# A change to a kernel

A Trainium2 kernel in Tile. Each change is traced through the code before it is run; then its result is given, and at the end why.

## The inputs

From the reference program:

~~~python
D_MODEL = 2048
BATCH = 1
SEQ = 256
DEPTH = 2
HEAD_DIM = 128
N_RET_HEADS = 6
N_ATT_HEADS = 6
N_GMLP_GROUPS = 4
RET_WIDTH = N_RET_HEADS * HEAD_DIM
ATT_WIDTH = N_ATT_HEADS * HEAD_DIM
GMLP_WIDTH = N_GMLP_GROUPS * HEAD_DIM
MIX_WIDTH = RET_WIDTH + ATT_WIDTH + GMLP_WIDTH
IN_SPLITS = (RET_WIDTH, RET_WIDTH, RET_WIDTH, RET_WIDTH,
             ATT_WIDTH, ATT_WIDTH, ATT_WIDTH,
             GMLP_WIDTH, GMLP_WIDTH)
IN_WIDTH = sum(IN_SPLITS)
RET_CHUNK = 128
ATT_BLOCK = 128
GMLP_CHUNK = 128
DILATED_PATTERNS = ((128, 1), (512, 4), (2048, 16))
D_FF = 5632
CONV_WIDTH = 3
ROPE_BASE = 10000.0
EPS = 1e-6
NEG_INF = -1e30
kernel_name = "hybrid_retention_dilated_gmlp_trunk"
_first_inputs = setup_inputs
_narrow_inputs = setup_inputs
~~~

The reference program's inputs, by name, type and shape:

~~~text
x: float32 [1, 256, 2048]
norm1_w: float32 [2, 2048]
w_in: float32 [2, 2048, 6400]
ret_norm_w: float32 [2, 768]
att_norm_w: float32 [2, 768]
gmlp_ln_w: float32 [2, 512]
gmlp_ws: float32 [2, 4, 128, 128]
gmlp_bs: float32 [2, 4, 128]
gmlp_out_w: float32 [2, 512]
w_out: float32 [2, 2048, 2048]
norm2_w: float32 [2, 2048]
w_up: float32 [2, 2048, 11264]
conv_w: float32 [2, 3, 11264]
conv_b: float32 [2, 11264]
w_down: float32 [2, 5632, 2048]
final_norm_w: float32 [2048]
~~~

## The kernel

This version passes the check below.

~~~python
from collections import deque
import concourse.bass as bass
import concourse.tile as tile
from concourse import mybir
from concourse.masks import make_identity
import concourse._compat as _compat
def _warn_once_fixed(msg, *args, **kwargs):
    kwargs.pop("level", None)
_compat.warn_once_per_call_stack = _warn_once_fixed
_compat.log.warn_once_per_call_stack = _warn_once_fixed
try:
    bass.log.warn_once_per_call_stack = _warn_once_fixed
except Exception:
    pass
F32 = mybir.dt.float32
F32R = mybir.dt.float32r
AF = mybir.ActivationFunctionType
ALU = mybir.AluOpType
AX = mybir.AxisListType
P = 128
D = 2048
S = 256
DEPTH = 2
H = 6
G = 4
DFF = 5632
NK = D // P
INW = 6400
UPW = 2 * DFF
NF = DFF // P
EPS = 1e-6
SCALE = P ** -0.5
RQ, RK, RV, RG, AQ, AK, AV, GU, GV = 0, 768, 1536, 2304, 3072, 3840, 4608, 5376, 5888
PIECE = 1024
PPC = 1
RAW = 5
CHUNK = PIECE * PPC
TOTAL = DEPTH * (D * INW + D * D + D * UPW + DFF * D) // P
NCHUNK = TOTAL // CHUNK
SLACK = 64
PLACES = ((32, 0), (0, 32))
LAYER_PIECES = TOTAL // PIECE // DEPTH
QK_PIECES = 2 * H * D // PIECE
AV_PIECES = H * D // PIECE
REST_PIECES = (2 * H + 2 * G) * D // PIECE
APART = 4
WARM = 7
FFN_PARTS = ((0, 16), (16, 32), (32, 44))
C_N1 = 0
C_N2 = C_N1 + DEPTH * NK
C_MIX = C_N2 + DEPTH * NK
C_FN = C_MIX + DEPTH * NK
C_BS = C_FN + NK
C_CONV = C_BS + DEPTH * G
NPAR = C_CONV + DEPTH * 88 * 4
K_LC = 0
K_RM = K_LC + 384
K_COS = K_RM + H * 256
K_SIN = K_COS + 256
NCST = K_SIN + 256
MIX_ROWS = [768 + i * P for i in range(6)] + [1536 + i * P for i in range(4)] + [i * P for i in range(6)]
Q_ATT, Q_GM, Q_RET = 0, 6, 10
def token_major(p):
    p %= LAYER_PIECES
    a, b = QK_PIECES + AV_PIECES, 2 * QK_PIECES + AV_PIECES
    return QK_PIECES <= p < a or b <= p < b + REST_PIECES
class Weights:
    def __init__(self, nc, stream, raw, hp, lp, ahead, step):
        self.nc, self.stream, self.raw, self.hp, self.lp = nc, stream, raw, hp, lp
        self.ahead, self.step = ahead, step
        self.plan = []
        self.pos = 0
        self.loaded = {}
        self.nload = 0
        self.parts = {}
        self.nsplit = 0
        self.npieces = TOTAL // PIECE
        self.stirred = False
        self.moved = 0
    def place(self, p):
        other = self.stirred and p - self.moved >= APART
        if other:
            self.stirred, self.moved = False, p
        a = PLACES[token_major(p)][other]
        return slice(a, a + PIECE)
    def load(self, upto):
        while self.nload < min(upto, NCHUNK):
            c = self.nload
            t = self.raw.tile([P, CHUNK], F32, name=f"raw{c}", tag="raw")
            self.nc.sync.dma_start(t, self.stream[c])
            self.loaded[c] = t
            self.nload += 1
    def first(self, c, *between):
        t = self.raw.tile([P, CHUNK], F32, name=f"raw{c}", tag="raw")
        for i, load in enumerate(between):
            load()
            sl = slice(i * CHUNK // 2, (i + 1) * CHUNK // 2)
            self.nc.sync.dma_start(t[:, sl], self.stream[c][:, sl])
        self.loaded[c] = t
        self.nload += 1
    def split_hi(self, p, halves=(0, 1)):
        c = p // PPC
        self.load(c + 1)
        src = self.loaded[c][:, (p % PPC) * PIECE : (p % PPC + 1) * PIECE]
        if p not in self.parts:
            at = self.place(p)
            hi = self.hp.tile([P, PIECE + SLACK], F32R, name=f"hi{p}", tag="hi")
            lo = self.lp.tile([P, PIECE + SLACK], F32R, name=f"lo{p}", tag="lo")
            self.parts[p] = (hi[:, at], lo[:, at], src)
        hi = self.parts[p][0]
        for h in self._halves(p, halves):
            self.nc.scalar.activation(hi[:, h], src[:, h], AF.Copy)
    def _halves(self, p, halves):
        if len(halves) == 2 and p:
            return [slice(0, PIECE)]
        return [slice(i * PIECE // 2, (i + 1) * PIECE // 2) for i in halves]
    def split_lo(self, p, halves=(0, 1)):
        hi, lo, src = self.parts[p]
        for h in self._halves(p, halves):
            self.nc.vector.tensor_tensor(lo[:, h], src[:, h], hi[:, h].bitcast(F32), op=ALU.subtract)
        if p % PPC == PPC - 1 and 1 in halves:
            self.loaded.pop(p // PPC)
            if p >= 2:
                self.load(p // PPC + RAW + 1)
    def take(self, mat, l, row, col, width):
        p, off = divmod(self.pos, PIECE)
        if off == 0:
            new = list(range(self.nsplit, min(p + (self.ahead if p >= 8 else 2 if p else 1) + 1, self.npieces)))
            self.nsplit += len(new)
            if p < 8:
                for q in new:
                    self.split_hi(q)
                    self.split_lo(q)
                self.step(0)
                self.step(1)
            else:
                self.step(0)
                self.step(1)
                for q in new:
                    self.split_hi(q)
                    self.split_lo(q)
            self.parts.pop(p - 1, None)
        assert off + width <= PIECE
        self.plan.append((mat, l, row, col, width))
        self.pos += width
        hi, lo, _ = self.parts[p]
        return hi[:, off : off + width], lo[:, off : off + width]
def trunk_kernel(tc, x0, xt, stream, par, cst, wst, lnw, out):
    from contextlib import ExitStack
    nc = tc.nc
    V, A, T, GP = nc.vector, nc.scalar, nc.tensor, nc.gpsimd
    ctx = ExitStack()
    with ctx:
        E = ctx.enter_context
        def pool(name, bufs=1):
            return E(tc.tile_pool(name=name, bufs=bufs))
        cp, xp, pp, qp = pool("cst"), pool("xres"), pool("px"), pool("qx")
        wk, fw = pool("mix"), pool("ffn")
        raw, hp, lp = pool("raw", RAW), pool("hi", 4), pool("lo", 4)
        ps = E(tc.tile_pool(name="ps", bufs=4, space=bass.MemoryType.PSUM))
        E(tc.manual_schedule())
        ev, bg = deque(), deque()
        WIDTH = 3
        fast = [False]
        def advance(q, n):
            for g in list(q)[:n]:
                try:
                    next(g)
                except StopIteration:
                    q.remove(g)
        def step(part):
            if part == 0:
                advance(ev, len(ev))
            else:
                if fast[0]:
                    advance(ev, len(ev))
                advance(bg, WIDTH)
        def until(cond):
            n = 0
            while not cond():
                n += 1
                assert n < 100
                step(0)
                step(1)
        def run(g):
            ev.append(g)
        W = Weights(nc, stream, raw, hp, lp, 3, step)
        live = [0]
        def matmul(*args, **kw):
            W.stirred = True
            T.matmul(*args, **kw)
        def transpose(*args):
            W.stirred = True
            T.transpose(*args)
        def mm():
            until(lambda: live[0] < 4)
            live[0] += 1
            return ps.tile([P, 512], F32, name="mm", tag="mm")
        def mt():
            return mm()[:, 0:S]
        def mx():
            return ps.tile([P, 512], F32, name="mx", tag="mx")
        ones = cp.tile([P, P], F32, name="ones")
        GP.memset(ones, 1.0)
        prm = cp.tile([P, NPAR], F32, name="prm")
        warm = cp.tile([P, 2], F32, name="warm")
        GP.memset(warm, 0.0)
        A.activation(warm, warm, AF.Copy)
        first = xp.tile([P, NK + 4 * S], F32, name="xg0", tag="xg0")
        XG = [first[:, NK:]] + [xp.tile([P, 4 * S], F32, name=f"xg{i}", tag=f"xg{i}") for i in range(1, 4)]
        X = [XG[j // 4][:, (j % 4) * S : (j % 4 + 1) * S] for j in range(NK)]
        h = NK + 2 * S
        W.first(0, lambda: nc.sync.dma_start(first[:, 0:h], x0[:, 0:h]), lambda: nc.sync.dma_start(first[:, h:], x0[:, h:]))
        W.load(2)
        nc.sync.dma_start(XG[1], xt[1])
        W.load(4)
        nc.sync.dma_start(XG[2], xt[2])
        nc.sync.dma_start(XG[3], xt[3])
        cs = cp.tile([P, NCST], F32, name="cs")
        ident = cp.tile([P, P], F32, name="ident")
        make_identity(nc, ident)
        mhalf = cp.tile([P, 12], F32, name="mhalf")
        GP.memset(mhalf, -0.5)
        hs_bufs = [cp.tile([P, S + 2], F32, name=f"hs{i}") for i in range(4)]
        for t in hs_bufs:
            GP.memset(t[:, 0:2], 0.0)
        LC = cs[:, K_LC : K_LC + 384]
        COS = cs[:, K_COS : K_COS + 256]
        SIN = cs[:, K_SIN : K_SIN + 256]
        t = mx()
        for _ in range(WARM):
            T.matmul(t[:, 0:P], ones, ones, start=True, stop=True)
        PX = [None] * NK
        QX = [None] * NK
        norm = {"n": 0}
        def pow_mhalf(dst, src, n, k):
            V.tensor_scalar(src, src, 1.0 / k, EPS, op0=ALU.mult, op1=ALU.add)
            GP.tensor_tensor(dst, src, mhalf[:, :n], op=ALU.pow)
        def split_hi(dst, src, w):
            A.activation(dst[:, 0:S], src, AF.Copy, scale=w)
        def split_lo(dst, src, w):
            V.scalar_tensor_tensor(dst[:, S : 2 * S], src, w, dst[:, 0:S].bitcast(F32),
                                   op0=ALU.mult, op1=ALU.subtract)
        def operand(j, wcol):
            w = first[:, j : j + 1] if wcol == C_N1 else prm[:, wcol + j : wcol + j + 1]
            p = pp.tile([P, 2 * S], F32R, name=f"p{j}", tag=f"p{j}")
            split_hi(p, X[j], w)
            yield
            split_lo(p, X[j], w)
            PX[j] = p
        def squares(j):
            if j == 0:
                norm["acc"] = cp.tile([P, S], F32, name="sqacc", tag="sqacc")
                norm["n"] = 0
                A.activation(norm["acc"], X[j], AF.Square)
            else:
                sq = temp()
                A.activation(sq, X[j], AF.Square)
                yield
                if j == NK - 1:
                    norm["end"] = sq
                else:
                    V.tensor_tensor(norm["acc"], norm["acc"], sq, op=ALU.add)
            norm["n"] += 1
        def weighted(m):
            A.activation(X[m], X[m], AF.Copy, scale=prm[:, C_FN + m : C_FN + m + 1])
            yield
        def both(*gens):
            gens = list(gens)
            while gens:
                for g in list(gens):
                    try:
                        next(g)
                    except StopIteration:
                        gens.remove(g)
                if gens:
                    yield
        def finish_norm(rot, final=False):
            while norm["n"] < NK:
                yield
            for _ in range(0 if final else 4 if W.pos < 10 * PIECE else 2):
                yield
            t = mx()
            for j in range(2):
                for i, part in enumerate((norm["acc"], norm["end"])):
                    matmul(t[:, j : j + 1], part[:, j * P : (j + 1) * P], ones[:, 0:1], start=i == 0, stop=i == 1)
            ms = cp.tile([P, 2], F32, name="ms", tag="ms")
            rcol = cp.tile([P, 2], F32, name="rcol", tag="rcol")
            V.tensor_scalar(ms, t[:, 0:2], 1.0 / D, EPS, op0=ALU.mult, op1=ALU.add)
            GP.tensor_tensor(rcol, ms, mhalf[:, 0:2], op=ALU.pow)
            diag = cp.tile([P, S], F32, name="diag", tag="diag")
            for j in range(2):
                V.tensor_scalar(diag[:, j * P : (j + 1) * P], ident, rcol[:, j : j + 1], None, op0=ALU.mult)
            yield
            t = mx()
            matmul(t[:, 0:S], ones, diag, start=True, stop=True)
            if final:
                rbc = t[:, 0:S]
            else:
                rbc = cp.tile([P, S], F32, name="rbc", tag="rbc")
                A.activation(rbc, t[:, 0:S], AF.Copy)
            norm["col"], norm["bc"] = rcol, rbc
            norm["ready"] = True
            if rot:
                for _ in range(12):
                    yield
                c = wk.tile([P, S], F32, name="cosr", tag="cosr")
                s = wk.tile([P, S], F32, name="sinr", tag="sinr")
                V.tensor_tensor(c, COS, rbc, op=ALU.mult)
                V.tensor_tensor(s, SIN, rbc, op=ALU.mult)
                norm["cos"], norm["sin"] = c, s
        def proj_t(mat, l, rows, cols, opnd, evac, lead):
            n = len(rows)
            groups = [list(range(lead))] + [[m] for m in range(lead, len(cols))]
            for g in groups:
                fast[0] = lead > 0 and W.pos > 0 and (len(g) > 1 or g[0] == len(cols) - 1)
                acc = {m: mt() for m in g}
                ends = [n] if len(g) == 1 else [4, 8, n] if W.pos == 0 else [8, n]
                for k0, k1 in zip([0] + ends, ends):
                    for m in g:
                        for k in range(k0, k1):
                            x = opnd(k)
                            hi, lo = W.take(mat, l, rows[k], cols[m], P)
                            xh, xl = x[:, 0:S], x[:, S : 2 * S]
                            terms = ((hi, xh), (hi, xl), (lo, xh)) if l == 0 else ((hi, xh), (lo, xh), (hi, xl))
                            for i, (w, v) in enumerate(terms):
                                T.matmul(acc[m], w, v, start=k == 0 and i == 0, stop=k == n - 1 and i == 2)
                        if k == n - 1:
                            run(evac(m, acc[m]))
        def moved(acc):
            t = temp()
            A.activation(t, acc, AF.Copy)
            live[0] -= 1
            return t
        def scaled(acc, out):
            if norm["ready"]:
                V.tensor_tensor(out, acc, norm["bc"], op=ALU.mult)
                live[0] -= 1
            else:
                t = moved(acc)
                yield
                yield from normed()
                V.tensor_tensor(out, t, norm["bc"], op=ALU.mult)
        def normed():
            while not norm["ready"]:
                yield
        def temp():
            return fw.tile([P, S], F32, name="t", tag="t", bufs=4)
        def proj_n(mat, l, col, width, evac):
            acc = [mm(), mm()]
            for k in range(NK):
                x = PX[k]
                hi, lo = W.take(mat, l, k * P, col, width)
                halves = [slice(c, c + S) for c in range(0, width, S)]
                for j in range(2):
                    xh, xl = x[:, j * P : (j + 1) * P], x[:, S + j * P : S + (j + 1) * P]
                    for i, (v, w) in enumerate(((xh, hi), (xh, lo), (xl, hi))):
                        for c in halves:
                            T.matmul(acc[j][:, c], v, w[:, c], start=k == 0 and i == 0 and c.start == 0,
                                     stop=k == NK - 1 and i == 2, skip_group_check=True)
            for j in range(2):
                evac(j, acc[j][:, 0:width])
                live[0] -= 1
        def p_of(k):
            until(lambda: PX[k] is not None)
            return PX[k]
        def q_of(k):
            until(lambda: QX[k] is not None)
            return QX[k]
        def mixed_block(slot, l, src, c0):
            t = mx()
            for j in range(2):
                transpose(t[:, j * P : (j + 1) * P], src[j][:, c0 : c0 + P], ident)
            q = qp.tile([P, 2 * S], F32R, name=f"q{slot}", tag=f"q{slot}")
            w = prm[:, C_MIX + l * NK + slot : C_MIX + l * NK + slot + 1]
            yield
            split_hi(q, t[:, 0:S], w)
            split_lo(q, t[:, 0:S], w)
            QX[slot] = q
        def attention(h, qk, av, done):
            for _ in range(h if h < WIDTH else 0):
                yield
            t = mx()
            q, k = qk[h][:, 0:S], qk[h][:, S : 2 * S]
            matmul(t[:, 0:P], q[:, 0:P], k[:, 0:P], start=True, stop=True)
            matmul(t[:, P : 3 * P], q[:, P : 2 * P], k, start=True, stop=True)
            yield
            s = wk.tile([P, 384], F32, name="s", tag="s", bufs=3)
            V.scalar_tensor_tensor(s, t[:, 0:384], SCALE, LC, op0=ALU.mult, op1=ALU.add)
            nm = wk.tile([P, 2], F32, name="nm", tag="nm", bufs=3)
            V.tensor_reduce(nm[:, 0:1], s[:, 0:P], axis=AX.X, op=ALU.max, negate=True)
            V.tensor_reduce(nm[:, 1:2], s[:, P:384], axis=AX.X, op=ALU.max, negate=True)
            yield
            den = wk.tile([P, 2], F32, name="den", tag="den", bufs=3)
            A.activation(s[:, 0:P], s[:, 0:P], AF.Exp, bias=nm[:, 0:1], accum_out=den[:, 0:1])
            A.activation(s[:, P:384], s[:, P:384], AF.Exp, bias=nm[:, 1:2], accum_out=den[:, 1:2])
            yield
            V.reciprocal(den, den)
            t = mx()
            for i in range(3):
                transpose(t[:, i * P : (i + 1) * P], s[:, i * P : (i + 1) * P], ident)
            yield
            pt = wk.tile([P, 384], F32, name="pt", tag="pt", bufs=3)
            A.activation(pt, t[:, 0:384], AF.Copy)
            yield
            c = slice(h * P, (h + 1) * P)
            t = mx()
            matmul(t[:, 0:P], pt[:, 0:P], av[0][:, c], start=True, stop=True)
            matmul(t[:, P : 2 * P], pt[:, P : 2 * P], av[0][:, c], start=True, stop=False)
            matmul(t[:, P : 2 * P], pt[:, 2 * P : 384], av[1][:, c], start=False, stop=True)
            yield
            for j in range(2):
                A.activation(av[j][:, c], t[:, j * P : (j + 1) * P], AF.Copy, scale=den[:, j : j + 1])
            done.append(h)
        def attention_out(l, av, done):
            while len(done) < H:
                yield
            yield from row_norm(av, 768)
            for h in range(H):
                bg.append(mixed_block(Q_ATT + h, l, av, h * P))
        def row_norm(src, n):
            ss = wk.tile([P, 2], F32, name="ss", tag="ss", bufs=2)
            for j in range(2):
                junk = wk.tile([P, 768], F32, name="junk", tag="junk")
                A.activation(junk[:, 0:n], src[j][:, 0:n], AF.Square, accum_out=ss[:, j : j + 1])
            yield
            r = wk.tile([P, 2], F32, name="rr", tag="rr", bufs=2)
            pow_mhalf(r, ss, 2, n)
            yield
            for j in range(2):
                V.tensor_scalar(src[j][:, 0:n], src[j][:, 0:n], r[:, j : j + 1], None, op0=ALU.mult)
            yield
        def retention(h, qk, rv, scale):
            t = mx()
            q, k = qk[h][:, 0:S], qk[h][:, S : 2 * S]
            matmul(t[:, 0:S], k[:, 0:P], q, start=True, stop=True)
            matmul(t[:, S : S + P], k[:, P : 2 * P], q[:, P : 2 * P], start=True, stop=True)
            yield
            m = cs[:, K_RM + h * S : K_RM + (h + 1) * S]
            s = wk.tile([P, 384], F32, name="rs", tag="pt", bufs=3)
            V.tensor_tensor(s[:, 0:S], t[:, 0:S], m, op=ALU.mult)
            V.tensor_tensor(s[:, S : S + P], t[:, S : S + P], m[:, 0:P], op=ALU.mult)
            yield
            c = slice(h * P, (h + 1) * P)
            t = mx()
            matmul(t[:, 0:P], s[:, 0:P], rv[0][:, c], start=True, stop=True)
            matmul(t[:, P : 2 * P], s[:, P : 2 * P], rv[0][:, c], start=True, stop=False)
            matmul(t[:, P : 2 * P], s[:, 2 * P : 384], rv[1][:, c], start=False, stop=True)
            yield
            for j in range(2):
                V.tensor_copy(rv[j][:, c], t[:, j * P : (j + 1) * P])
            yield
            ss = wk.tile([P, 2], F32, name="rss", tag="rss", bufs=3)
            for j in range(2):
                junk = wk.tile([P, 768], F32, name="junk", tag="junk")
                A.activation(junk[:, 0:P], rv[j][:, c], AF.Square, accum_out=ss[:, j : j + 1])
            yield
            r = wk.tile([P, 2], F32, name=f"rr{h}", tag=f"rr{h}")
            pow_mhalf(r, ss, 2, P)
            yield
            scale[h] = r
        def ret_out(l, rv, rg, scale, h):
            while h not in scale:
                yield
            r = scale[h]
            c = slice(h * P, (h + 1) * P)
            for j in range(2):
                V.scalar_tensor_tensor(rv[j][:, c], rv[j][:, c], r[:, j : j + 1], rg[j][:, c],
                                       op0=ALU.mult, op1=ALU.mult)
            yield
            yield from mixed_block(Q_RET + h, l, rv, h * P)
        def gmlp_v(gv, vsum, lw, done):
            V.tensor_scalar(vsum, vsum, -1.0 / 512, None, op0=ALU.mult)
            for j in range(2):
                V.tensor_scalar(gv[j], gv[j], vsum[:, j : j + 1], None, op0=ALU.add)
            yield
            vs = wk.tile([P, 2], F32, name="vs", tag="vs")
            for j in range(2):
                junk = wk.tile([P, 768], F32, name="junk", tag="junk")
                A.activation(junk[:, 0:512], gv[j], AF.Square, accum_out=vs[:, j : j + 1])
            yield
            r = wk.tile([P, 2], F32, name="vr", tag="vr")
            pow_mhalf(r, vs, 2, 512)
            yield
            for j in range(2):
                V.scalar_tensor_tensor(gv[j], gv[j], r[:, j : j + 1], lw, op0=ALU.mult, op1=ALU.mult)
            yield
            done.append(0)
        def gmlp(l, gu, gv, ws, done):
            while not done:
                yield
            yield
            for j in range(2):
                t = mx()
                for g in range(G):
                    c = slice(g * P, (g + 1) * P)
                    matmul(t[:, c], ws[:, c], gv[j][:, c], start=True, stop=True)
                yield
                for g in range(G):
                    c = slice(g * P, (g + 1) * P)
                    b = C_BS + l * G + g
                    V.scalar_tensor_tensor(gu[j][:, c], t[:, c], prm[:, b : b + 1], gu[j][:, c],
                                           op0=ALU.add, op1=ALU.mult)
            yield from row_norm(gu, 512)
            for g in reversed(range(G)):
                bg.appendleft(mixed_block(Q_GM + g, l, gu, g * P))
        def first_operands(i, a=0, b=4):
            for j in range(4 * i + a, 4 * i + b):
                yield from operand(j, C_N1)
        def all_of(g):
            for _ in g:
                pass
        def later_operands():
            def sq(i):
                gens = [squares(j) for j in range(4 * i, 4 * i + 4)]
                for g in gens:
                    next(g, None)
                for g in gens:
                    all_of(g)
            all_of(first_operands(1))
            yield
            sq(0)
            for i in (2, 3):
                all_of(first_operands(i))
            for i in (1, 2, 3):
                yield
                sq(i)
        def layer_params(l):
            ws = wk.tile([P, 512], F32, name="ws", tag="ws")
            lw = wk.tile([P, 512], F32, name="lw", tag="lw")
            norm["ws"], norm["lw"] = ws, lw
            for _ in range(8 if l == 0 else 1):
                yield
            if l == 0:
                nc.sync.dma_start(cs, cst)
                yield
                yield
                nc.sync.dma_start(prm, par)
                yield
                yield
            nc.sync.dma_start(ws, wst[l])
            nc.sync.dma_start(lw, lnw[l])
            GP.affine_select(ws, ws, pattern=[[0, G], [1, P]], compare_op=ALU.is_ge, fill=0.0, base=0,
                             channel_multiplier=-1)
        for i in range(2):
            all_of(first_operands(0, 2 * i, 2 * i + 2))
            W.split_hi(0, (i,))
            W.split_lo(0, (i,))
        W.nsplit = 1
        run(later_operands())
        for l in range(DEPTH):
            run(layer_params(l))
            norm["ready"] = False
            bg.append(finish_norm(True))
            allrows = [k * P for k in range(NK)]
            QX[:] = [None] * NK
            aqk, rqk = [None] * H, [None] * H
            def att_qk(m, acc):
                h, half = m // 2, m % 2
                if half == 0:
                    aqk[h] = qp.tile([P, 2 * S], F32, name=f"aqk{h}", tag=f"q{Q_ATT + h}")
                yield from scaled(acc, aqk[h][:, half * S : (half + 1) * S])
            proj_t("w_in", l, allrows, [c + h * P for h in range(H) for c in (AQ, AK)], p_of, att_qk, 4)
            fast[0] = False
            def col_evac(dst, c0, w, func, sums=None):
                def ev_n(j, acc):
                    until(lambda: norm["ready"])
                    kw = {} if sums is None else dict(accum_out=sums[:, j : j + 1])
                    A.activation(dst[j][:, c0 : c0 + w], acc, func, scale=norm["col"][:, j : j + 1], **kw)
                return ev_n
            def pair(name, w):
                return [wk.tile([P, w], F32, name=f"{name}{j}", tag=f"{name}{j}") for j in range(2)]
            av = pair("av", 768)
            for c0, w in ((0, 512), (512, 256)):
                proj_n("w_in", l, AV + c0, w, col_evac(av, c0, w, AF.Copy))
            adone = []
            for h in range(H):
                bg.append(attention(h, aqk, av, adone))
            bg.append(attention_out(l, av, adone))
            def ret_qk(m, acc):
                h, half = m // 2, m % 2
                if half == 0:
                    rqk[h] = qp.tile([P, 2 * S], F32, name=f"rqk{h}", tag=f"q{Q_RET + h}")
                o = rqk[h][:, half * S : (half + 1) * S]
                t = moved(acc)
                yield
                sw = wk.tile([P, S], F32, name="sw", tag="sw", bufs=2)
                A.activation(sw[0:64, :], t[64:128, :], AF.Copy)
                A.activation(sw[64:128, :], t[0:64, :], AF.Copy)
                V.tensor_tensor(o, t, norm["cos"], op=ALU.mult)
                yield
                V.tensor_tensor(sw, sw, norm["sin"], op=ALU.mult)
                V.tensor_tensor(o, o, sw, op=ALU.add)
            proj_t("w_in", l, allrows, [c + h * P for h in range(H) for c in (RQ, RK)], p_of, ret_qk, 0)
            rv = pair("rv", 768)
            for c0, w in ((0, 512), (512, 256)):
                proj_n("w_in", l, RV + c0, w, col_evac(rv, c0, w, AF.Copy))
            rscale = {}
            for h in range(H):
                bg.append(retention(h, rqk, rv, rscale))
            gv, gu = pair("gv", 512), pair("gu", 512)
            vsum = wk.tile([P, 2], F32, name="vsum", tag="vsum")
            proj_n("w_in", l, GV, 512, col_evac(gv, 0, 512, AF.Gelu_apprx_tanh, vsum))
            vdone = []
            bg.appendleft(gmlp_v(gv, vsum, norm["lw"], vdone))
            proj_n("w_in", l, GU, 512, col_evac(gu, 0, 512, AF.Gelu_apprx_tanh))
            bg.appendleft(gmlp(l, gu, gv, norm["ws"], vdone))
            rg = pair("rg", 768)
            for c0, w, heads in ((0, 512, range(0, 4)), (512, 256, range(4, 6))):
                proj_n("w_in", l, RG + c0, w, col_evac(rg, c0, w, AF.Silu))
                for h in heads:
                    bg.append(ret_out(l, rv, rg, rscale, h))
            def ev_out(wcol):
                def ev_x(m, acc):
                    V.tensor_tensor(X[m], X[m], acc, op=ALU.add)
                    live[0] -= 1
                    if wcol is not None:
                        yield
                        yield from both(squares(m), operand(m, wcol) if wcol >= 0 else weighted(m))
                return ev_x
            PX[:] = [None] * NK
            proj_t("w_out", l, MIX_ROWS, [m * P for m in range(NK)], q_of, ev_out(C_N2 + l * NK), 4)
            norm["ready"] = False
            bg.append(finish_norm(False))
            conv = C_CONV + l * 352
            def conv_col(ch, i):
                return prm[:, conv + ch * 4 + i : conv + ch * 4 + i + 1]
            hsn, an = [0], [0]
            A_TAGS = ("gu0", "gu1", "gv0", "gv1")
            def up_evac(f0):
                gate = {}
                def ev_up(m, acc):
                    f, val = f0 + m // 2, m % 2
                    ch = f + NF * val
                    hs = hs_bufs[hsn[0] % len(hs_bufs)]
                    hsn[0] += 1
                    yield from scaled(acc, hs[:, 2 : S + 2])
                    yield
                    a = wk.tile([P, 512], F32, name="a", tag=A_TAGS[an[0] % 4])[:, 0:S]
                    an[0] += 1
                    A.activation(a, hs[:, 2 : S + 2], AF.Identity, scale=conv_col(ch, 2), bias=conv_col(ch, 3))
                    yield
                    V.scalar_tensor_tensor(a, hs[:, 1 : S + 1], conv_col(ch, 1), a, op0=ALU.mult, op1=ALU.add)
                    V.scalar_tensor_tensor(a, hs[:, 0:S], conv_col(ch, 0), a, op0=ALU.mult, op1=ALU.add)
                    yield
                    if val == 0:
                        A.activation(a, a, AF.Silu)
                        gate[f] = a
                        return
                    V.tensor_tensor(a, a, gate.pop(f), op=ALU.mult)
                    yield
                    q = qp.tile([P, 2 * S], F32R, name=f"q{f - f0}", tag=f"q{f - f0}")
                    A.activation(q[:, 0:S], a, AF.Copy)
                    yield
                    V.tensor_tensor(q[:, S : 2 * S], a, q[:, 0:S].bitcast(F32), op=ALU.subtract)
                    QX[f - f0] = q
                return ev_up
            for i, (f0, f1) in enumerate(FFN_PARTS):
                last = i == len(FFN_PARTS) - 1
                QX[:] = [None] * NK
                cols = [c for f in range(f0, f1) for c in (f * P, DFF + f * P)]
                proj_t("w_up", l, allrows, cols, p_of, up_evac(f0), 4)
                wcol = None
                if last:
                    PX[:] = [None] * NK
                    wcol = C_N1 + (l + 1) * NK if l < DEPTH - 1 else -1
                proj_t("w_down", l, [f * P for f in range(f0, f1)], [m * P for m in range(NK)], q_of, ev_out(wcol), 4)
        norm["ready"] = False
        bg.append(finish_norm(False, True))
        until(lambda: norm["ready"])
        bc = norm["bc"][:, None, :].to_broadcast([P, 2, S])
        for q in range(8):
            o = XG[q // 2][:, (q % 2) * 512 : (q % 2 + 1) * 512]
            ov = o.rearrange("p (a b) -> p a b", a=2)
            V.tensor_tensor(ov, ov, bc, op=ALU.mult)
            nc.sync.dma_start(out[q], o)
        assert W.pos == TOTAL
        return W.plan
def _constants():
    import numpy as np
    c = np.zeros((P, NCST), np.float32)
    i = np.arange(P)
    d = i[:, None] - i[None, :]
    def count(d):
        n = ((d >= 0) & (d <= 128)).astype(np.int64)
        n += (d >= 0) & (d % 4 == 0)
        n += (d >= 0) & (d % 16 == 0)
        return np.where(n > 0, np.log(np.maximum(n, 1).astype(np.float64)), -1e30)
    c[:, K_LC : K_LC + 128] = count(d)
    c[:, K_LC + 128 : K_LC + 256] = count(d + 128)
    c[:, K_LC + 256 : K_LC + 384] = count(d)
    for h in range(H):
        lg = np.log1p(-(2.0 ** (-5.0 - h)))
        e = (-d).astype(np.float64)
        t = np.where(e >= 0, np.exp(np.maximum(e, 0) * lg), 0.0) * SCALE
        f = np.exp((128 + e) * lg) * SCALE
        c[:, K_RM + h * 256 : K_RM + h * 256 + 128] = t
        c[:, K_RM + h * 256 + 128 : K_RM + (h + 1) * 256] = f
    half = P // 2
    inv = (np.float32(10000.0) ** (-np.arange(half, dtype=np.float32) / np.float32(half))).astype(np.float32)
    ang = np.arange(S, dtype=np.float32)[None, :] * inv[:, None]
    co, si = np.cos(ang), np.sin(ang)
    c[:, K_COS : K_COS + S] = np.concatenate([co, co], 0)
    c[:, K_SIN : K_SIN + S] = np.concatenate([-si, si], 0)
    return c
def _pack(inputs, plan):
    import numpy as np
    a = {k: np.asarray(inputs[k]) for k in inputs}
    f32 = np.float32
    stream = np.empty((P, TOTAL), f32)
    pos = 0
    for mat, l, row, col, w in plan:
        stream[:, pos : pos + w] = a[mat][l, row : row + P, col : col + w]
        pos += w
    stream = np.ascontiguousarray(stream.reshape(P, NCHUNK, CHUNK).transpose(1, 0, 2))
    par = np.empty((P, NPAR), f32)
    def col(v):
        return v.reshape(-1, P).T
    for l in range(DEPTH):
        par[:, C_N1 + l * NK : C_N1 + (l + 1) * NK] = col(a["norm1_w"][l])
        par[:, C_N2 + l * NK : C_N2 + (l + 1) * NK] = col(a["norm2_w"][l])
        mixw = np.concatenate([a["att_norm_w"][l], a["gmlp_out_w"][l], a["ret_norm_w"][l]])
        par[:, C_MIX + l * NK : C_MIX + (l + 1) * NK] = col(mixw)
        par[:, C_BS + l * G : C_BS + (l + 1) * G] = a["gmlp_bs"][l].T
        cv = np.concatenate([a["conv_w"][l], a["conv_b"][l][None]], 0)
        par[:, C_CONV + l * 352 : C_CONV + (l + 1) * 352] = cv.reshape(4, 88, P).transpose(2, 1, 0).reshape(P, 352)
    par[:, C_FN : C_FN + NK] = col(a["final_norm_w"])
    n1 = col(a["norm1_w"][0])
    xt = np.ascontiguousarray(a["x"][0].T.reshape(4, 4, P, S).transpose(0, 2, 1, 3).reshape(4, P, 4 * S))
    wst = np.ascontiguousarray(a["gmlp_ws"].transpose(0, 3, 1, 2).reshape(DEPTH, P, 512))
    lnw = np.ascontiguousarray(np.broadcast_to(a["gmlp_ln_w"][:, None, :], (DEPTH, P, 512)))
    x0 = np.concatenate([n1, xt[0]], 1)
    return {"x0": x0, "xt": xt, "stream": stream, "par": par, "cst": _constants(), "wst": wst, "lnw": lnw}
_SHAPES = {"x0": (P, NK + 4 * S), "xt": (4, P, 4 * S), "stream": (NCHUNK, P, CHUNK), "par": (P, NPAR), "cst": (P, NCST),
           "wst": (DEPTH, P, 512), "lnw": (DEPTH, P, 512)}
def kernel(**inputs):
    import numpy as np
    import concourse.bacc as bacc
    from concourse.bass_utils import run_bass_kernel_spmd
    nc = bacc.Bacc("TRN2", target_bir_lowering=False, num_devices=1)
    args = [nc.dram_tensor(f"in_{k}_dram", s, F32, kind="ExternalInput").ap() for k, s in _SHAPES.items()]
    args.append(nc.dram_tensor("out_0_dram", (8, P, 512), F32, kind="ExternalOutput").ap())
    with tile.TileContext(nc) as tc:
        plan = trunk_kernel(tc, *args)
    arrays = {f"in_{k}_dram": v for k, v in _pack(inputs, plan).items()}
    r = run_bass_kernel_spmd(nc, [arrays], core_ids=[0])
    y = r.results[0]["out_0_dram"].reshape(8, P, 2, S).transpose(3, 0, 2, 1)
    return np.ascontiguousarray(y).reshape(1, S, D)
~~~

## The check

Each version is built for the chip and then run in the instruction-level simulator with its race detector on. The run must end, and the outputs must be finite and agree with the reference within bounds. A version can fail by a data race, a semaphore race, a deadlock, NaN or inf, wrong values, a read of memory that it has not written, or a refusal by the build. The simulator fills memory that was never written with NaN and refuses most reads of bytes that still belong to an earlier tile. Tile gives a tile its slot at its first write; tiles of one tag take their slots in the order in which the code first writes them, while other ready work may be reordered; a deadlock over slots is found when the kernel is built. The race detector takes semaphore waits and drains, with what follows from them, as order. Queue order serves between TensorE's matmuls and transposes, except in the row-tile case below; on another engine it does not order a compute instruction's write after an earlier compute instruction's read, whatever the distance. It also counts as data races, when nothing orders them, two engines on one PSUM bank and 32-partition quadrant, reads included; two matmuls from different row tiles of one tiling mode into one bank and quadrant; and two Pool instructions in which different Q7 cores both read or both write the same 16 partitions, the cores being counted from each operand's start partition. A wait on an engine's compute instruction covers its earlier compute instructions. Most reads of SBUF or PSUM bytes last written under another tensor's name are refused, padding included.

## Change 1, to the kernel above

~~~diff
--- before.py
+++ after.py
@@ -44,7 +44,7 @@
 AV_PIECES = H * D // PIECE
 REST_PIECES = (2 * H + 2 * G) * D // PIECE
 APART = 4
-WARM = 7
+WARM = 9
 FFN_PARTS = ((0, 16), (16, 32), (32, 44))
 C_N1 = 0
 C_N2 = C_N1 + DEPTH * NK
@@ -215,6 +215,7 @@
         nc.sync.dma_start(XG[1], xt[1])
         W.load(4)
         nc.sync.dma_start(XG[2], xt[2])
+        W.load(5)
         nc.sync.dma_start(XG[3], xt[3])
         cs = cp.tile([P, NCST], F32, name="cs")
         ident = cp.tile([P, P], F32, name="ident")
@@ -520,8 +521,11 @@
             all_of(first_operands(1))
             yield
             sq(0)
-            for i in (2, 3):
-                all_of(first_operands(i))
+            yield
+            yield
+            all_of(first_operands(2))
+            yield
+            all_of(first_operands(3))
             for i in (1, 2, 3):
                 yield
                 sq(i)
@@ -668,12 +672,22 @@
         norm["ready"] = False
         bg.append(finish_norm(False, True))
         until(lambda: norm["ready"])
-        bc = norm["bc"][:, None, :].to_broadcast([P, 2, S])
-        for q in range(8):
+        def product(eng, q, by):
             o = XG[q // 2][:, (q % 2) * 512 : (q % 2 + 1) * 512]
             ov = o.rearrange("p (a b) -> p a b", a=2)
-            V.tensor_tensor(ov, ov, bc, op=ALU.mult)
+            eng.tensor_tensor(ov, ov, by[:, None, :].to_broadcast([P, 2, S]), op=ALU.mult)
+            return o
+        for q in range(8):
+            if q == 6:
+                continue
+            o = product(V, q, norm["bc"])
+            if q == 0:
+                bc2 = cp.tile([P, S], F32, name="rbc", tag="rbc")
+                A.activation(bc2, norm["bc"], AF.Copy)
+                o2 = product(GP, 6, bc2)
             nc.sync.dma_start(out[q], o)
+            if q == 3:
+                nc.sync.dma_start(out[6], o2)
         assert W.pos == TOTAL
         return W.plan
 def _constants():
~~~

### Trace

1. Hunks in order.
 - `WARM` goes from 7 to 9: two more fp32 matmuls into one `mx` bank.
 - `W.load(5)` brings chunk 4 into the `raw` tag (5 slots) before the `XG[3]` load.
 - `later_operands` gets extra yields, so `PX[8..15]` and the squares come at other trips. It touches tags `p8..p15`, `t` (4 slots) and `sqacc`.
 - The tail moves product q=6 to `GP` through `bc2` (tag `rbc`, 1 slot), with its store issued after store 3.

2. Warm-up. `T.matmul(t[:, 0:P], ones, ones, start=True, stop=True)` overwrites the same 128 columns each time, and nobody reads them. Nine starts need nothing that seven did not. `ones` is written by `GP.memset` before. Closed.

3. Raw slots. `first(0)` and `load(2)` and `load(4)` fill chunks 0..3, and chunk 4 takes the fifth slot with nothing to wait for. Later, `split_lo(2)` calls `load(2 + 5 + 1)`. `nload` is now 5, so it issues 5, 6, 7 instead of 4..7. Those reuse the slots of chunks 0, 1, 2, whose splits are already written in the code by then. Closed by `while self.nload < min(upto, NCHUNK)`.

4. Are `PX[8..15]` there in time? One piece is 8 takes of 128 columns. The first group has four columns and ends [4, 8, 16]. Pieces 0-1 cover k 0..3, pieces 2-3 cover k 4..7, and pieces 4, 5, 6, 7 are columns m = 0, 1, 2, 3 with k 8..15. Each piece start makes one `step(0)` and one `step(1)`; call them A0..A7. New order:
 - A0: operands 4..7.
 - A1: `sq(0)`.
 - A2: empty yield.
 - A3: operands 8..11.
 - A4: operands 12..15.
 - A5: `sq(1)`.
 - A6: `sq(2)`.
 - A7: `sq(3)`.

 `p_of(8)` comes after A3, and `p_of(12)` after A4. No `until` trips, so no extra steps. The operands are in time.

5. What moved is the squares. Before, `sq(1)`, `sq(2)`, `sq(3)` ran at A2, A3, A4. They now run three steps later. `finish_norm` waits for `norm["n"]` = 16, then yields `4 if W.pos < 10 * PIECE`.
 - Before: yields at A4, A5, A6, A7, the matmuls on `norm["acc"]` and `norm["end"]` at A8, `rbc` and `ready` at A9.
 - Now: at A7 `W.pos` is 7*1024, so again four yields, at A7, A8, A9, A10. The matmuls come at A11, and `A.activation(rbc, ...)` and `ready` at A12, in `step(1)`.

6. Who holds tag `t`? `temp()` has `bufs=4`. Users are the squares and `moved(acc)`, called in `scaled` while `norm["ready"]` is false. The moved copy stays live until `V.tensor_tensor(out, t, norm["bc"], op=ALU.mult)`, which needs `rbc`. Column m=0 ends with piece 4, so its evacuation starts at A5. m=1 starts at A6, m=2 at A7, m=3 at A8. Column 4 is pieces 8-9, so its evacuation starts at A10. Column 5 is pieces 10-11 and starts at A12.

7. The old version by the same count: `norm["end"]` plus e0, e1, e2 fill four slots by A7. e3 is written at A8 `step(0)`, one part before the finish matmuls at A8 `step(1)`. Act then waits for a PE instruction whose inputs (`acc`, `end`) are already produced, and pieces 8 and 9 are already split. That wait resolves. Column 4 is evacuated at A10, after `ready` at A9, so it takes no temp. At most four evacuation temps exist before `ready`.

8. New version, middle trips. At A6 `sq(2)` writes four temps while e0 holds one slot. The fourth square waits for the Vector add of the first, which needs only that square. At A7 e0 and e1 hold two; squares 14 and 15 wait for adds 12 and 13, likewise free to run. These waits resolve. After A7 the four slots hold e0, e1, `end`, e2.

9. A8: e3's `A.activation(t, acc, AF.Copy)` needs a slot. The first to be freed is `end`, by the finish matmuls written at A11. Before them on TensorE stand all matmuls of pieces 8, 9, 10. Is piece 10 split before e3? At p=7 `new` reaches piece 9. At p=8 the steps run first, then `for q in new` splits 10 and 11. So `split_hi(10)` stands behind e3 on Act. In written order: e3 waits for the finish matmuls, these stand behind piece 10's matmuls, those wait for `split_hi(10)`, and that stands behind e3. This is a cycle.

10. Could another order escape it? The Trainium skill calls ScalarE a strict FIFO, and TensorE pulls only LDWEIGHTS ahead while MATMULs keep program order. Only the builder could reorder, and `E(tc.manual_schedule())` is entered, which reads as keeping the written order; its inside is not printed. Suppose piece 10's split did move ahead. A second cycle remains at A10: e4 is a fifth evacuation copy, since `ready` comes only at A12. With e0..e3 held, e4 needs e0's release, which needs `rbc`, an Act instruction written at A12, behind e4. e5 at A12 `step(0)` adds a sixth. Only free reordering on Act would save the build.

11. Tail. `bc2` takes the single `rbc` slot. The earlier `rbc` has its last readers in the last layer's `scaled`, long written. Act reads the PSUM `norm["bc"]` and Vector reads the same bank; Tile orders a same-bank pair of engines. `GP` reads `bc2` and `XG[3]` columns 0..511, both SBUF, so Pool is legal there. Vector's q=7 uses columns 512..1023, which are disjoint. `o2` is set at q == 0, before `out[6]` at q == 3. `continue` skips only q=6, so all eight stores are issued. No fault here.

12. Weighing. The warm-up, the raw load and the tail look sound. The postponed squares lengthen the life of tag `t` past its four slots: e0..e2 and `end` block e3, and then e0..e3 block e4, each against work behind it on Act. The forecast is a slot deadlock, found while the kernel is built. The remaining doubt is how far the schedule may move Act work past a blocked copy.

Verdict before the run: it deadlocks (chance of passing: 14 in 100).

### Result

The version deadlocked.

~~~text
DeadlockException: Deadlock detected!
Tile t_503 (needed by I-504, InstActivation from kernel.py::333) is waiting for a slot of tag 't' (without tag= or offset=, a tile's tag is its name) of pool 'ffn' (bufs=4); all of that tag's slots are held by t_387, t_431, t_469, t_475.
Tile raw15_509 (needed by I-510, InstDMACopy from kernel.py::90) is waiting for a slot of tag 'raw' of pool 'raw' (bufs=5); all of that tag's slots are held by raw10_288, raw11_330, raw12_372, raw13_417, raw14_461.
If the tiles on a line above must be live at the same time, raise bufs= for their tag or give some of them another tag.
  line 757, in kernel: with tile.TileContext(nc) as tc:
~~~

## Trying a fix

Step 9: t_503 is e3's copy, held off by t_387 (e0), t_431 (e1), t_469 (`end`) and t_475 (e2). raw15_509 waits behind it, since raw10_288 needs piece 10's split. The finish matmuls must come at A8; shortening their delay also cures step 10.

~~~diff
--- before.py
+++ after.py
@@ -280,5 +280,5 @@
             while norm["n"] < NK:
                 yield
-            for _ in range(0 if final else 4 if W.pos < 10 * PIECE else 2):
+            for _ in range(0 if final else 1 if W.pos < 10 * PIECE else 2):
                 yield
             t = mx()
~~~

With one delay yield, at A7, the finish matmuls come at A8 and `ready` at A9, as in the passing kernel. They need only squares already written and frees `end` for e3; e4 at A10 takes no temp. No slot or SBUF byte is added, and later norms keep two yields. The placement by `stirred` returns to the old trips. The remaining risk is a fault in the tail that the deadlock hid. Chance of passing: 90 in 100.

The patched version passed the check.

The run confirms that the one changed count removes the deadlock with every line of the change kept; it was not run on a chip. It gives up three of the four delay yields. "must come at A8" is too strict: with `bufs=4`, A8 is the latest trip that serves, and by the count no delay yield, which gives A7, or six slots in `temp()` would also do (neither was run). "later norms keep two yields" is false of the last, which has `0 if final`.

## Why change 1 failed

When all slots of its tag are held, a tile waits until one is released, and under this kernel's `tc.manual_schedule()` ScalarE and TensorE matmuls keep the written order. So the release may not depend, directly or through another engine, on ScalarE work written behind the waiting copy; the message shows the slots held, the code that order.

Before the change, the finish matmuls stood ahead of piece 8's, and `ready` came at A9, before column 4's evacuation at A10.

On a chip. The build stops while the instructions are being ordered, so no program exists and nothing reaches a chip.

The trace in hindsight. The forecast was right, and by the real cause. Step 9 decided it: e3 at A8, `end` freed only at A11, piece 10 split behind e3. Step 5 supplied the recount that made it visible.

The message settles the doubt about reordering on Act: the copy stayed in front of piece 10's split, as step 10 took `manual_schedule` to mean, a guess resting on unprinted insides. The waits that step 8 closed did resolve, since the build stopped later, at I-504.

Step 10's second cycle was never met. The patched version does not have it: `ready` falls at A9, before column 4 is evacuated at A10. Steps 2, 3, 4 and 11 cleared the warm-up, the raw load, the operands and the tail. The patched version keeps all that code and passes.

To carry over. When yields postpone the producers of a value that releases temporaries, recount at each step who holds every slot of the tag. Then check whether the releasing instruction depends on work written behind the blocked allocation on the same engine.
